# A change to a kernel

A Trainium2 kernel in raw Bass. Each change is traced through the code before it is run; then its result is given, and at the end why.

## The inputs

From the reference program:

~~~python
D_MODEL = 1024
BATCH = 1
SEQ = 1024
DEPTH = 1
DEC_BATCH = 8
DEC_SEQ = 4
PAST_LEN = 2048
PAGE_SIZE = 128
DH = 64
NSA_H = 8
NSA_KVH = 2
NSA_R = NSA_H // NSA_KVH
CMP_L = 32
CMP_S = 16
CMP_HID = 128
SEL_L = 64
SEL_N = 16
WIN = 512
SSD_H = 8
SSD_P = 64
SSD_INNER = SSD_H * SSD_P
SSD_G = 2
SSD_N = 64
SSD_CONV = 4
SSD_CONV_DIM = SSD_INNER + 2 * SSD_G * SSD_N
SSD_CHUNK = 128
DIL_PAIRS = ((128, 1), (512, 4), (2048, 16))
DIL_HG = 4
DIL_H = DIL_HG * len(DIL_PAIRS)
MEM_LEN = 256
MEM_H = 4
MEM_DH = 64
D_FF = 2816
FFN_CONV = 3
Q_BLOCK = 128
EPS = 1e-6
NEG = -1.0e30
FORCE_BONUS = 1.0e4
IN_SIZES = (NSA_H * DH, 6 * NSA_KVH * DH, 3 * NSA_H, SSD_INNER, SSD_CONV_DIM, SSD_H, 3 * DIL_H * DH, 3 * D_MODEL)
IN_COLS = sum(IN_SIZES)
kernel_name = 'hybrid_nsa_ssd_dilated_decoder_step'
~~~

The reference program's inputs, by name, type and shape:

~~~text
x_prompt: float32 [1, 1024, 1024]
x_sample: float32 [8, 4, 1024]
cache_nsa_kv: float32 [1, 160, 128, 4, 2, 64]
cache_nsa_win: float32 [1, 8, 512, 2, 2, 64]
state_ssm: float32 [1, 8, 8, 64, 64]
state_ssd_conv: float32 [1, 8, 3, 768]
cache_dil_w128: float32 [1, 8, 128, 2, 4, 64]
cache_dil_w512: float32 [1, 8, 512, 2, 4, 64]
cache_dil_w2048: float32 [1, 8, 2048, 2, 4, 64]
cache_mem_kv: float32 [1, 8, 256, 2, 4, 64]
state_ffn_conv: float32 [1, 8, 2, 5632]
page_table: int32 [8, 16]
mem_prompt: float32 [1, 256, 1024]
norm_g: float32 [1, 6, 1024]
w_in: float32 [1, 1024, 7968]
nsa_pe: float32 [1, 2, 32, 64]
nsa_cmp_w1: float32 [1, 2, 2048, 128]
nsa_cmp_w2: float32 [1, 2, 128, 64]
ssd_conv_w: float32 [1, 4, 768]
ssd_conv_b: float32 [1, 768]
ssd_dt_bias: float32 [1, 8]
ssd_a_log: float32 [1, 8]
ssd_d: float32 [1, 8]
ssd_norm_g: float32 [1, 512]
w_br_a: float32 [1, 512, 1024]
w_br_b: float32 [1, 512, 1024]
w_br_c: float32 [1, 256, 1024]
w_out: float32 [1, 1024, 1024]
mem_norm_g: float32 [1, 1024]
w_mq: float32 [1, 1024, 256]
w_mkv: float32 [1, 1024, 512]
w_mo: float32 [1, 256, 1024]
ffn_w_up: float32 [1, 1024, 5632]
ffn_conv_w: float32 [1, 3, 5632]
ffn_conv_b: float32 [1, 5632]
ffn_w_down: float32 [1, 2816, 1024]
~~~

## The kernel

This version passes the check below. Parts that the changes do not touch are left out, as marked.

~~~python
from contextlib import ExitStack
import numpy as np
import concourse.bass as bass
from concourse import mybir
F32 = mybir.dt.float32
I32 = mybir.dt.int32
ALU = mybir.AluOpType
ACT = mybir.ActivationFunctionType
AX = mybir.AxisListType
P = 128
D = 1024
DK = D // P
SEQ = 1024
PT = SEQ // P
DB, DT = 8, 4
NS = DB * DT
TOK = SEQ + NS
# ... lines 18 to 22 left out
NSA_H, KVH, NSA_R = 8, 2, 4
CMP_L, CMP_S, HID = 32, 16, 128
SEL_L, SEL_N = 64, 16
WIN = 512
SH, SP, SG, SN = 8, 64, 2, 64
# ... lines 28 to 34 left out
DFF = 2816
FFK = DFF // P
# ... lines 37 to 54 left out
DCOL = 2 * DH + 4
# ... lines 56 to 65 left out
    def sb(self, name, shape, dt=F32):
        return self.stack.enter_context(self.nc.sbuf_tensor(f"{self.name}_{name}", shape, dt))
    def ps(self, name, shape):
        return self.stack.enter_context(self.nc.psum_tensor(f"{self.name}_{name}", shape, F32))
    def sem(self, name):
        self.sems.append(self.nc.alloc_semaphore(f"{self.name}_{name}"))
        return self.sems[-1]
def clear(nc, pool):
    for sem in Stage.used:
# ... lines 75 to 84 left out
        self.pe, self.act, self.dve, self.pool, self.sp = pe, act, dve, pool, sp
# ... lines 86 to 115 left out
class Dense:
    RING = 4
    def __init__(self, nc, st, u_T, ins, proj, graw, parts):
# ... lines 119 to 122 left out
        self.ps = [st.ps(f"ps{i}", [P, 512]) for i in range(2)]
        self.w_in = [st.sem("w0_in"), st.sem("w1_in")]
        self.product = st.sem("product")
# ... lines 126 to 155 left out
    def load(self, sp, i):
        kind, a, n = self.parts[i]
        if kind == "proj":
            sp.dma_start(self.view(i), self.w_k[:, :, a:a + n]).then_inc(self.w_in[i % 2], 16)
        else:
            for x in range(2):
                m, b = divmod(a + x, 3)
                sp.dma_start(self.view(i)[:, :, x, :], self.w_gate[:, :, b, m * P:(m + 1) * P]).then_inc(self.w_in[i % 2], 16)
# ... lines 164 to 166 left out
        rows, cols = self.shape(u)
# ... lines 168 to 186 left out
    def lane(self, n_units, on_act=(0,), ready=None, settle=True):
# ... lines 188 to 190 left out
        def pe_program(pe):
            for u in range(lo, hi):
# ... lines 193 to 195 left out
                if j == 0:
                    pe.wait_ge(self.w_in[i % 2], self.landed[i])
# ... lines 198 to 217 left out
                mm.then_inc(self.product, 1)
                yield
        def copy_out(eng, copy, sides):
            for u in range(lo, hi):
                for _ in range(DK - 1):
                    yield
                if u % 2 in sides:
                    rows, cols = self.shape(u)
                    eng.wait_ge(self.product, u + 1)
# ... lines 227 to 232 left out
                    copy(self.ob[0:rows, u % ring, 0:cols], self.ps[u % 2][0:rows, 0:cols]).then_inc(self.copied[u % 2], 1)
# ... lines 234 to 238 left out
        def sp_program(sp):
# ... lines 240 to 244 left out
            for u in range(lo, hi):
                i, j = self.units[u]
                if j == 1 and i + 1 < len(parts):
                    if i >= 1:
                        sp.wait_ge(self.product, self.first[i])
# ... lines 250 to 259 left out
def front_lanes(nc, st, ins, outs, u_T, x_rows, ident, ident_in, copied):
    RING = 4
# ... lines 262 to 271 left out
    rows = junk[:, :].rearrange("p (t c) -> p t c", c=cols)
    ps = st.ps("ps", [P, 4, P])
    gain_in, gain_turned, gain_ready = st.sem("gain_in"), st.sem("gain_turned"), st.sem("gain_ready")
    x_in, w_in = [st.sem(f"x_in{i}") for i in range(RING)], st.sem("w_in")
    squared, meaned, rooted, scaled = st.sem("squared"), st.sem("meaned"), st.sem("rooted"), st.sem("scaled")
    turned, product, kv_copied, stored = st.sem("turned"), st.sem("product"), st.sem("kv_copied"), st.sem("stored")
# ... lines 278 to 298 left out
    def pe_memory(pe):
        yield from pe_tiles(pe, second)
        pe.wait_ge(w_in, 16)
        pe.wait_ge(copied, 2 * own)
        for t in range(MEM // P):
# ... lines 304 to 310 left out
            mm.then_inc(product, 1)
# ... lines 312 to 336 left out
    def act_memory(act):
        act.dma_start(w[:, :, :], ins["w_mkv"][0].rearrange("(k p) n -> p k n", p=P)).then_inc(w_in, 16)
# ... lines 339 to 363 left out
    def dve_memory(dve):
        yield from dve_tiles(dve, second)
        for t in range(MEM // P):
            for k in range(DK - 1):
                yield
            dve.wait_ge(product, t + 1)
# ... lines 370 to 389 left out
def cache_moves(ins, proj, outs):
# ... lines 391 to 417 left out
    for name, w in (("nsa_win", WIN), ("dil128", 128)):
        src = ins["cache_nsa_win" if name == "nsa_win" else f"cache_dil_w{w}"]
# ... lines 420 to 426 left out
def copies_lane(moves, moved):
    def act_program(act):
        for target, source in moves:
            act.dma_start(target, source).then_inc(moved, 16)
            yield
    return Lane(len(moves), act=act_program)
def nsa_prompt_lane(nc, st, ins, proj, kc_T, vc, oa_T, ident):
# ... lines 434 to 492 left out
    def blocks(i):
# ... lines 494 to 570 left out
        before = []
# ... lines 572 to 584 left out
    def copy_group(eng, group, out, src):
        eng.wait_ge(turned, group + 1)
        if group % 2 == 0:
            eng.copy(out, src).then_inc(copied[0], 1)
        else:
            eng.tensor_copy(out, src).then_inc(copied[1], 1)
# ... lines 591 to 603 left out
    def act_program(act):
# ... lines 605 to 618 left out
        def take_out(s):
            r, i = steps[s]
            act.wait_ge(pv, group0[s + 1] - group0[0])
            act.copy(oa[:, r, i * P:(i + 1) * P], O[s % 2][:, :]).then_inc(out_made, 1)
# ... lines 623 to 635 left out
    def dve_program(dve):
# ... lines 637 to 651 left out
        def shift(s):
# ... lines 653 to 656 left out
            if i >= 4:
                dve.tensor_tensor(t[:, :, 0:4:2], t[:, :, 0:4:2], t[:, :, 1:4:2], ALU.max).then_inc(topped, 1)
                dve.wait_ge(topped, sum(x >= 4 for _, x in steps[0:s + 1]))
            dve.tensor_scalar(neg[:, s % 3, :, 1:3], t[:, :, 0:4:2], -1.0e20, -(DH ** -0.5), ALU.max, ALU.mult)
            dve.tensor_scalar(neg[:, s % 3, :, 0:1], t[:, :, 4:5], -1.0e20, -(DH ** -0.5), ALU.max, ALU.mult).then_inc(shifted, 1)
        def weight(s):
            r, i = steps[s]
            dve.wait_ge(exped, 6 * (s + 1))
            gate = eg[:, i, :].rearrange("p (g x) -> p g x", g=KVH)[:, :, 3 * r:3 * r + 3]
            dve.scalar_tensor_tensor(rs[:, s % 3], sums[:, s % 3], 1.0e-30, gate, ALU.max, ALU.mult).then_inc(inverted, 1)
# ... lines 667 to 753 left out
def dil_prompt_lane(nc, st, ins, proj, o_dil, od_T, ident):
# ... lines 755 to 808 left out
    FIRST_PREP, NP = 2, len(preps)
# ... lines 810 to 888 left out
    def copy_group(eng, group, out_, src):
        eng.wait_ge(turned, group + 1)
        if group % 2 == 0:
            eng.copy(out_, src).then_inc(copied[0], 1)
        else:
            eng.tensor_copy(out_, src).then_inc(copied[1], 1)
# ... lines 895 to 1002 left out
    def sp_program(sp):
# ... lines 1004 to 1028 left out
        for s, _ in pairs:
            n, t = divmod(s, PT)
            if s == 0:
                sp.wait_ge(turned, prep_group[0, NP - 1] + 1)
# ... lines 1033 to 1039 left out
            if t == FIRST_PREP + NP and n + 2 < NR:
                sp.wait_ge(turned, prep_group[n + 1, NP - 1] + 1)
# ... lines 1042 to 1048 left out
def compress_lane(nc, st, ins, proj, kc_T, vc, ident, written):
# ... lines 1050 to 1053 left out
    rows = st.sb("rows", [P, 2, CMP_S, cols])
# ... lines 1055 to 1061 left out
    gate = st.sb("gate", [P, 2, KVH, P])
# ... lines 1063 to 1086 left out
    def sp_program(sp):
        def load(n, part):
            if n >= 2:
                sp.wait_ge(packs, n - 1)
            for j in part:
                page = sp.value_load(pages[0:1, n * NPAGES + j:n * NPAGES + j + 1],
                                     min_val=0, max_val=ins["cache_nsa_kv"].shape[1] - 1)
                src = ins["cache_nsa_kv"][0, bass.ds(page, 1)].rearrange("o (c l) s h d -> (o c) l (s h d)", l=CMP_S)
                sp.dma_start(rows[j * per_page:(j + 1) * per_page, n % 2], src[:, :, 0:cols]).then_inc(rows_in[n % 2], 16)
# ... lines 1096 to 1132 left out
    def pe_program(pe):
# ... lines 1134 to 1142 left out
        for n in range(seqs):
            m, blocks = size(n)
# ... lines 1145 to 1183 left out
    def copy_groups(eng, n, side):
        m = size(n)[0]
        for g in range(8):
            s, h, l0 = groups(g)
            if g % 2 == side:
# ... lines 1189 to 1192 left out
                (eng.copy if side == 0 else eng.tensor_copy)(dst, T[g % 2][:, :, 0:m]).then_inc(copied[side], 1)
            if g % 2:
                yield
    def act_program(act):
        yield
        for n in range(seqs):
            m, blocks = size(n)
# ... lines 1200 to 1207 left out
            for s in range(2):
                act.wait_ge(outs_copied, n * 2 + s + 1)
                dst, src = (kc_T[n, :, 0:blocks], out[:, 0, 0:blocks]) if s == 0 else (vc[n, 0:blocks, :], out[0:blocks, 1, :])
                act.dma_start(dst, src).then_inc(stored[s], 16)
# ... lines 1212 to 1214 left out
    def dve_program(dve):
# ... lines 1216 to 1221 left out
        for n in range(seqs):
            m, blocks = size(n)
            yield from copy_groups(dve, n, 1)
            for s in range(2):
# ... lines 1226 to 1228 left out
                dve.scalar_tensor_tensor(hid[:, s, :, 0:blocks], H[s][:, :, 0:blocks], bias[:, s:s + 1],
                                         gate[:, s, :, 0:blocks], ALU.add, ALU.mult).then_inc(acted, 1)
# ... lines 1231 to 1239 left out
def ssd(nc, ins, outs, proj, y_b, ident, beside):
# ... lines 1241 to 1244 left out
    with Stage(nc, "ssd") as st:
# ... lines 1246 to 1279 left out
        state = st.sb("state", [P, NH2 * SP])
# ... lines 1281 to 1297 left out
        def setup_pool(pool):
            pool.memset(small[:, :, :], 0.0).then_inc(zeroed, 1)
            pool.memset(x4[0:SCONV - 1, 0, :, :], 0.0).then_inc(zeroed, 1)
            pool.memset(state[:, :], 0.0).then_inc(zeroed, 1)
# ... lines 1302 to 1582 left out
        def act_chunk(act, n, slot, m, sample):
            act.wait_ge(bc_turned, n + 1)
            act.copy(bcT[:, :, 0:m], TS[:, 0:2 * P].rearrange("p (i j) -> p i j", i=2)[:, :, 0:m]).then_inc(bc_copied, 1)
# ... lines 1586 to 1610 left out
        def dve_chunk(dve, n, slot, m, sample):
# ... lines 1612 to 1627 left out
            if not sample:
                dve.wait_ge(st_made, n + 1)
                dve.tensor_tensor(v3(state[:, :], NH2), v3(state[:, :], NH2), wide(cs(P, slot, "dec"), SP), ALU.mult).then_inc(decayed, 1)
                dve.wait_ge(decayed, n + 1)
                dve.tensor_tensor(state[:, :], state[:, :], TS[:, 256:512], ALU.add).then_inc(st_updated, 1)
# ... lines 1633 to 1682 left out
        def last_pe(pe):
# ... lines 1684 to 1687 left out
            for b in range(DB + 2):
# ... lines 1689 to 1695 left out
                if b >= 1:
# ... lines 1697 to 1701 left out
                    src = new[:, a % 2, :] if a < DB else state[:, :]
# ... lines 1703 to 1715 left out
        def last_act(act):
            yield
            for b in range(DB + 1):
                act.wait_ge(s_turned, b + 1)
                act.copy(h_raw[:, b] if b < DB else last_rows[:, :, :], R[b % 2][:, 0:2, :]).then_inc(s_copied, 1)
# ... lines 1721 to 1735 left out
def nsa_sample_lane(nc, st, ins, proj, kc_T, vc, o_cmp, o_sel, o_win, ident):
    NB, BS = 2, DB // 2
# ... lines 1738 to 1824 left out
        rows = proj[t0:t0 + BS * DT, C_KV + 2 * P:C_KV + 6 * P].rearrange("x (i s c) -> x i s c", i=2, s=2)
# ... lines 1826 to 1909 left out
    def copy(dve, g, pairs):
        dve.wait_ge(turned, g + 1)
        for out_, src in pairs:
            mm = dve.tensor_copy(out_, src)
        mm.then_inc(copied[g % 2], 1)
# ... lines 1915 to 1926 left out
    def act_program(act):
# ... lines 1928 to 1966 left out
        act.wait_ge(stored, 16 * 3 * BS * KVH * NB)
# ... lines 1968 to 2304 left out
def branch_weights_lane(nc, st, proj, o_dil, lse, gates):
# ... lines 2306 to 2308 left out
    small_in, cleared, small, gated = st.sem("w_in"), st.sem("w_cleared"), st.sem("w_small"), st.sem("w_gated")
# ... lines 2310 to 2316 left out
    def sp_program(sp):
        yield
        sp.wait_ge(cleared, 1)
        for g in range(NG):
            for pair in range(2):
                src = o_dil[g, :, pair, 2 * DH:DCOL]
                sp.dma_start(stats[:, 0:PT, g, pair, :], src[0:SEQ].rearrange("(t p) c -> p t c", p=P)).then_inc(small_in, 16)
                sp.dma_start(stats[0:NS, PT, g, pair, :], src[SEQ:TOK]).then_inc(small_in, 16)
# ... lines 2325 to 2357 left out
def merge_branches(nc, ins, proj, graw, o_cmp, o_sel, o_win, oa_T, od_s, od_T, y_b, ident, lse, gates, o_T, mix_T, taps, w_out, w_out_in, early):
    n, NG, RING, BANKS = len(TILES), len(DIL), 4, 6
    third, half = TOK // 3, SEQ // 2
    HALVES = [(pair, x) for x in range(2) for pair in range(2)]
    K, NB = 3, DFF // P
# ... lines 2363 to 2368 left out
    with Stage(nc, "mix") as st:
# ... lines 2370 to 2372 left out
        d_T = st.sb("d_T", [P, 2, NG, half])
        d_in = st.sb("d_in", [NS, NG, 2, 2 * DH])
        wb = st.sb("wb", [P, 2, OK, P])
        tap_raw = st.sb("tap_raw", [2 * NB, K + 1, P])
        gate = st.sb("gate", [P, 2, 3, TOK])
# ... lines 2378 to 2382 left out
        parts_T = [d_T[:, 0], d_T[:, 1], gate[:, 1, :, 0:half], gate[:, 1, :, half:SEQ]]
# ... lines 2384 to 2387 left out
        w_in = [st.sem("w_in0"), st.sem("w_in1")]
# ... lines 2389 to 2394 left out
        def load_block(sp, m):
            s = m % 2
            for b, (lo, hi) in enumerate(ranges):
                if b == 0:
                    for g in range(KVH):
                        sp.dma_start(wb[g * DH:(g + 1) * DH, s, lo:hi, :], w_a[g, :, :, m * P:(m + 1) * P]).then_inc(w_in[s], 16)
                else:
                    sp.dma_start(wb[:, s, lo:hi, :], branches[b][:, :, m * P:(m + 1) * P]).then_inc(w_in[s], 16)
                sp.dma_start(gate[:, s, b, :], graw[b, m * P:(m + 1) * P, :]).then_inc(g_in[s], 16)
# ... lines 2404 to 2409 left out
        with nc.Block() as block:
            @block.sync
            def _(sp):
                def load_d_T(i):
                    pair, x = HALVES[i]
                    for g in range(NG):
                        sp.dma_start(parts_T[i][:, g, :], od_T[g, pair, :, x * half:(x + 1) * half]).then_inc(dT_landed[i], 16)
# ... lines 2417 to 2440 left out
            def _(pe):
# ... lines 2442 to 2450 left out
                def turn(u, x):
                    if x < n:
                        m = TILES[x][1]
                        pe.wait_ge(y_landed[x % RING], 16 * (x // RING + 1))
                        blocks, rows = [y_in[0:m, x % RING, k * P:(k + 1) * P] for k in range(4)], m
                    elif x == n:
                        pe.wait_ge(summed_d, 5)
                        blocks, rows = [d_in[:, 0, k, :] for k in range(2)], NS
                    elif x == n + 1:
                        pe.wait_ge(summed_a, 5)
                        blocks, rows = [a_r[:, r, :] for r in range(NSA_R)], NS
                    else:
                        pe.wait_ge(tap_in, 16 * (K + 1))
                        blocks, rows = [tap_raw[:, k, :] for k in range(K + 1)], 2 * NB
                    for i, block_ in enumerate(blocks):
                        mm = pe.transpose(B4[u % BANKS][:, i, 0:rows], block_, ident[0:rows, 0:rows])
                    mm.then_inc(turned, 1)
                for u, (kind, x) in enumerate(UNITS[:U0]):
# ... lines 2469 to 2473 left out
                for m in range(DK):
                    s = m % 2
                    pe.wait_ge(w_in[s], 64 * (m // 2 + 1))
                    for c in range(3):
                        for b, (lo, hi) in enumerate(ranges):
# ... lines 2479 to 2485 left out
            def _(act):
                for i, o in enumerate((o_cmp, o_sel, o_win)):
# ... lines 2488 to 2493 left out
                for x, (k0, k, r0, m) in enumerate(places):
# ... lines 2495 to 2498 left out
                    act.copy(o_T[:, k0:k0 + k, r0:r0 + m], B4[bank_of("turn", x)][:, 0:k, 0:m]).then_inc(copied, 1)
                act.wait_ge(turned, n + 3)
                act.copy(taps[:, :, :], B4[bank_of("turn", n + 2)][:, 0:K + 1, 0:2 * NB]).then_inc(copied, 1)
                for m in range(DK):
                    s = m % 2
                    act.wait_ge(g_in[s], 48 * (m // 2 + 1))
                    for b in range(3):
                        act.activation(gate[:, s, b, :], gate[:, s, b, :], ACT.Sigmoid).then_inc(gated, 1)
            @block.vector
            def _(dve):
# ... lines 2509 to 2523 left out
                for m in range(DK):
                    s = m % 2
                    dve.wait_ge(gated, 3 * (m + 1))
                    for c in range(3):
                        cols = slice(c * third, (c + 1) * third)
                        out, i = mix_T[:, m, cols], 3 * m + c
                        for b in range(3):
# ... lines 2531 to 2534 left out
                            dve.tensor_tensor(out if b == 0 else part[:, i % 2, b - 1, :], gate[:, s, b, cols],
# ... lines 2536 to 2542 left out
            def _(pool):
                clear(nc, pool)
                def total(i):
# ... lines 2546 to 2550 left out
                    pool.tensor_tensor(o_T[:, 8 + pair, x * half:(x + 1) * half], parts_T[i][:, 0, :], parts_T[i][:, 2, :],
# ... lines 2552 to 2564 left out
def project_down(nc, lhs_T, weight, gain_row, x_rows, out_rows, ident, rows_out):
# ... lines 2566 to 2568 left out
    ORDER = ([("P1", p) for p in range(PAIRS)] + [("P2", 0), ("P2", 1), ("P2", 2), ("samples", 0), ("P2", 3)]
# ... lines 2570 to 2572 left out
    def after(m, p=PAIRS - 1):
        return ORDER.index((m, p)) + 1
    with Stage(nc, "down") as st:
# ... lines 2576 to 2587 left out
        w_in = {(b, i): st.sem(f"{b}_in{i}") for b, ends in cuts.items() for i in range(len(ends) - 1)}
        product, folded, totalled = st.sem("product"), st.sem("folded"), st.sem("totalled")
# ... lines 2590 to 2620 left out
        with nc.Block() as block:
            @block.sync
            def _(sp):
                for b, ends in cuts.items():
                    j = int(b[2]) - 1
                    for i in range(len(ends) - 1):
                        k = slice(ends[i], ends[i + 1])
                        sp.dma_start(w[:, k, HALF * j:HALF * (j + 1)], w_k[:, k, HALF * j:HALF * (j + 1)]).then_inc(w_in[b, i], 16)
# ... lines 2629 to 2635 left out
                sp.wait_ge(product, after("P3"))
# ... lines 2637 to 2646 left out
            def _(pe):
                def half_product(bank, lhs, rhs, p, start):
                    for k in range(KH):
                        mm = pe.matmul(bank[:, :], lhs[:, k, P * p:P * (p + 1)], rhs[:, k, :], start=(start and k == 0), stop=(k == KH - 1), skip_group_check=not start)
                    mm.then_inc(product, 1)
                for i in range(len(cuts["B11"]) - 1):
                    pe.wait_ge(w_in["B11", i], 16)
                    for k in range(cuts["B11"][i], cuts["B11"][i + 1]):
                        for p in range(PAIRS):
                            mm = pe.matmul(X[p][:, :], A("A11")[:, k, P * p:P * (p + 1)], B("B11")[:, k, :], start=(k == 0), stop=(k == KH - 1))
                            if k == KH - 1:
                                mm.then_inc(product, 1)
                for i in range(len(cuts["B21"]) - 1):
                    pe.wait_ge(w_in["B21", i], 16)
                for p in range(3):
                    half_product(Y[p], A("A12"), B("B21"), p, True)
                pe.wait_ge(w_in["B12", 0], 16)
                pe.wait_ge(w_in["B22", 0], 16)
# ... lines 2665 to 2668 left out
                mm.then_inc(product, 1)
# ... lines 2670 to 2699 left out
            def _(act):
# ... lines 2701 to 2708 left out
                for p in range(PAIRS):
                    act.wait_ge(product, after("P1", p))
                    act.copy(top[:, p, 0, :], X[p][:, :]).then_inc(held1, 1)
                act.wait_ge(product, after("samples", 0))
# ... lines 2713 to 2715 left out
                for p in range(PAIRS):
                    act.wait_ge(product, after("P5", p))
                    act.copy(kept(0, p), quarters(later_bank(p)[:, :])).then_inc(held5, 1)
                for p in range(PAIRS):
                    act.wait_ge(product, after("P3", p))
                    act.copy(kept(1, p), quarters(later_bank(p)[:, :])).then_inc(held53, 1)
# ... lines 2722 to 2725 left out
                for p in range(PAIRS):
                    act.wait_ge(product, after("P4", p))
                    act.copy(bottom(p)[:, 0, :], later_bank(p)[:, :]).then_inc(held4, 1)
# ... lines 2729 to 2732 left out
            def _(dve):
# ... lines 2734 to 2736 left out
                def corner(p):
                    dve.wait_ge(held1, p + 1)
                    dve.wait_ge(product, after("P2", p))
                    y = Y[0] if p == 3 else Y[p]
                    dve.tensor_tensor(top[:, p, 0, :], top[:, p, 0, :], y[:, :], ALU.add).then_inc(c11, 1)
                def scale(i, total, out, src, gains):
# ... lines 2743 to 2746 left out
                    dve.scalar_tensor_tensor(out, src, ss[:, 3, i:i + 1], gains, ALU.mult, ALU.mult).then_inc(scaled, 1)
# ... lines 2748 to 2758 left out
                dve.wait_ge(product, after("P1"))
# ... lines 2760 to 2762 left out
                dve.wait_ge(product, after("samples", 0))
# ... lines 2764 to 2771 left out
                dve.wait_ge(product, after("P5"))
# ... lines 2773 to 2776 left out
                for p in range(PAIRS):
                    dve.wait_ge(held53, p + 1)
                    dve.wait_ge(product, after("P6", p))
# ... lines 2780 to 2784 left out
                for p in range(PAIRS):
                    dve.wait_ge(held4, p + 1)
                    dve.wait_ge(product, after("P7", p))
# ... lines 2788 to 2801 left out
def load_up(eng, ins, w, w_in, m, slot):
    w_up = ins["ffn_w_up"][0].rearrange("(k p) (a n) -> p k a n", p=P, a=2)
    for a in range(2):
        eng.dma_start(w[:, slot, :, a, :], w_up[:, :, a, bass.ds(m * P, P)]).then_inc(w_in[slot], 16)
def ffn_up(nc, ins, outs, u_T, g_T, w, w_in, taps, ident, moved, rows_out):
    quarter, half = TOK // 4, TOK // 2
    KH = DK // 2
    K = 3
    pad = K - 1
    seg = DT + pad
    s0 = pad + SEQ
    width = s0 + DB * seg
    conv = width - pad
    tail = pad + DB * pad
    NB = DFF // P
    cut = SEQ - 3 * quarter
    ORDER = [(p, x) for p in ("P1", "P2", "P6", "P7", "P5", "P3", "P4") for x in range(2)]
    NP = len(ORDER)
    ADDS = ("C11 0", "C11 1", "U 0", "U 1", "V 0", "V 1", "C22 0", "C22 1", "C22 s", "W 0", "W 1",
            "C12 0", "C12 1", "C12 s", "C21 0", "C21 1")
# ... lines 2822 to 2827 stand in the diff
        S = st.sb("S", [P, 3, KH, P])
        T = st.sb("T", [P, 3, KH, half])
        h = st.sb("h", [P, 2, 2, width])
# ... lines 2831 to 2842 stand in the diff
        silu, multiplied, aside = st.sem("silu"), st.sem("multiplied"), st.sem("aside")
        packed, last_turned, last_copied = st.sem("packed"), st.sem("last_turned"), st.sem("last_copied")
        last_rows = u_T[0:tail].rearrange("p k t -> p (k t)")[:, 0:2 * NB * P]
        windows = []
# ... lines 2847 to 2855 stand in the diff
            return n_of(it, slot, NA, NA + ADDS.index(name) + 1)
        def A(slot, i, j):
            return w[:, slot, KH * j:KH * (j + 1), i, :]
        def B(i, j, x):
            return u_T[:, KH * i:KH * (i + 1), half * j + quarter * x:half * j + quarter * (x + 1)]
        def t_of(i, x):
# ... lines 2862 to 2864 left out
        def parts_of(n, a):
            out = g_T[:, bass.ds(n, 1), :].rearrange("p o t -> p (o t)")
            return ((out[:, 0:SEQ], c[:, a, 0:SEQ]),
                    (out[:, SEQ:TOK].rearrange("p (b t) -> p b t", t=DT), segments(c[:, a, :])[:, :, 0:DT]))
        def n_of(it, slot, per, add=0):
            return it * (2 * per) + (per * slot + add)
# ... lines 2871 to 2884 stand in the diff
            @block.tensor
            def _(pe):
                last_reader = dict(P2="C11", P6="U", P5="V", P7="W", P3="C12", P4="C21")
                operands = dict(P1=(lambda slot: A(slot, 0, 0), lambda x: B(0, 0, x)), P2=(lambda slot: A(slot, 0, 1), lambda x: B(1, 0, x)),
                                P6=(lambda slot: S[:, 0], lambda x: t_of(1, x)), P7=(lambda slot: S[:, 1], lambda x: B(0, 1, x)),
                                P5=(lambda slot: A(slot, 1, 0), lambda x: t_of(0, x)), P3=(lambda slot: S[:, 2], lambda x: B(1, 1, x)),
                                P4=(lambda slot: A(slot, 1, 1), lambda x: t_of(2, x)))
# ... lines 2892 to 2898 stand in the diff
                            pe.wait_ge(held, n_of(it, slot, 2, 1 + y))
                        else:
                            name = f"{last_reader[q]} {'s' if q == 'P3' and y == 1 else y}"
                            pe.wait_ge(summed, added(it, slot, name) - (NA if i < RING else 0))
                        if p in weights_made:
                            pe.wait_ge(S_made, n_of(it, slot, 4, weights_made[p]))
                        if p in inputs_made:
                            pe.wait_ge(T_made, inputs_made[p][x])
                        lhs, rhs = operands[p]
                        for k in range(KH):
# ... lines 2909 to 2921 stand in the diff
                pe.wait_ge(summed, NA + NA * NB)
                for g in range(NB // 2):
                    if g >= 4:
                        pe.wait_ge(last_copied, g - 3)
                    for i in range(4):
                        a, n = divmod(4 * g + i, NB)
# ... lines 2928 to 2930 left out
            def _(act):
                def hold(it, slot):
                    act.wait_ge(summed, added(it, slot, "C12 s") - NA)
                    for x in range(2):
                        act.wait_ge(product, n_of(it, slot, NP, after("P1", x)))
                        act.copy(kept[:, 0, x, :], bank("P1", x)[:, 0:quarter]).then_inc(held, 1)
                def gate(it, slot):
# ... lines 2938 to 2947 stand in the diff
                    gate(it, 0)
                    hold(it + 1, 0)
                    gate(it, 1)
                hold(NB // 2 - 1, 1)
                for slot in range(2):
                    gate(NB // 2 - 1, slot)
                for g in range(NB // 2):
                    act.wait_ge(last_turned, g + 1)
                    act.copy(last_rows[:, g * 4 * P:(g + 1) * 4 * P], ps[g % 4][0:tail, :]).then_inc(last_copied, 1)
            @block.vector
# ... lines 2958 to 2968 stand in the diff
                    dve.wait_ge(packed, n_of(it, slot, 2, 2))
                    for x in range(2):
                        dve.wait_ge(held, n_of(it, slot, 2, 1 + x))
                        made(it, slot, "P2", x)
                        at = pad + quarter * x
                        add(h[:, slot, 0, at:at + quarter], kept[:, 0, x, :], bank("P2", x)[:, 0:quarter])
# ... lines 2975 to 2977 left out
                def second_half(it, slot, a, p):
                    row = h[:, slot, a, :]
                    for x in range(2):
                        made(it, slot, p, x)
                        at, n = pad + half + quarter * x, quarter if x == 0 else cut
                        add(row[:, at:at + n], kept[:, 0, x, 0:n], bank(p, x)[:, 0:n])
                    add(segments(row)[:, :, pad:seg], kept[:, 0, 1, cut:quarter].rearrange("p (b t) -> p b t", t=DT),
                        bank(p, 1)[:, cut:quarter].rearrange("p (b t) -> p b t", t=DT))
                def second_sums(it, slot):
# ... lines 2987 to 2995 left out
                    for x in range(2):
                        made(it, slot, "P4", x)
                        dve.wait_ge(summed, added(it, slot, f"W {x}"))
                        at = pad + quarter * x
                        add(h[:, slot, 1, at:at + quarter], kept[:, 1, x, :], bank("P4", x)[:, 0:quarter])
                def convolve(it, slot, a):
                    row, out = h[:, slot, a, :], c[:, a, 0:conv]
                    base = 12 + 3 * a
                    if a == 0:
                        n = it * 2 + slot
                        for i in range(2):
                            dve.tensor_copy(now[:, :, i:i + 1], taps[:, :, bass.ds(n + i * NB, 1)]).then_inc(now_copied, 1)
                        dve.wait_ge(st_copied, n_of(it, slot, 1, 2))
                        dve.wait_ge(summed, added(it, slot, "C21 1"))
                        dve.wait_ge(now_copied, n_of(it, slot, 2, 2))
                        dve.wait_ge(multiplied, n_of(it, slot, 2, 2))
                    dve.tensor_scalar(out, row[:, 0:conv], now[:, 0, a:a + 1], now[:, K, a:a + 1],
                                      ALU.mult, ALU.add).then_inc(convolved, 1)
                    for k in range(1, K):
                        dve.wait_ge(convolved, n_of(it, slot, 6, base + k))
                        dve.scalar_tensor_tensor(out, row[:, k:k + conv], now[:, k, a:a + 1], out,
                                                 ALU.mult, ALU.add).then_inc(convolved, 1)
                def gate(it, slot):
                    dve.wait_ge(convolved, n_of(it, slot, 6, 18))
                    for i, (out, cs) in enumerate(parts_of(it * 2 + slot, 0)):
                        dve.wait_ge(gated, n_of(it, slot, 2, 1 + i))
                        dve.tensor_tensor(out, out, cs, ALU.mult).then_inc(silu, 1)
                def both(now_at, before):
# ... lines 3024 to 3026 left out
                    gate(*before)
                    second_sums(*now_at)
                    states(*now_at)
                dve.sem_inc(st_copied, 1)
                dve.sem_inc(convolved, 12)
                dve.sem_inc(summed, NA)
# ... lines 3033 to 3036 left out
                for x in range(2):
                    dve.tensor_tensor(B(0, 1, x), B(1, 1, x), B(0, 1, x), ALU.subtract).then_inc(T_made, 1)
                dve.wait_ge(T_made, 4)
                for x in range(2):
                    dve.tensor_tensor(t_of(2, x), B(1, 0, x), t_of(1, x), ALU.subtract).then_inc(T_made, 1)
# ... lines 3042 to 3048 stand in the diff
                both((NB // 2 - 1, 1), (NB // 2 - 1, 0))
                for a in range(2):
                    convolve(NB // 2 - 1, 1, a)
                gate(NB // 2 - 1, 1)
            @block.gpsimd
# ... lines 3054 to 3060 stand in the diff
                    pool.tensor_tensor(A(slot, 1, 0), A(slot, 1, 0), A(slot, 1, 1), ALU.add).then_inc(S_made, 1)
                    pool.wait_ge(S_made, n + 2)
                    pool.tensor_tensor(S[:, 0], A(slot, 1, 0), A(slot, 0, 0), ALU.subtract).then_inc(S_made, 1)
                    pool.wait_ge(S_made, n + 3)
                    pool.tensor_tensor(S[:, 2], A(slot, 0, 1), S[:, 0], ALU.subtract).then_inc(S_made, 1)
                def pack(it, slot):
                    pool.wait_ge(summed, added(it, slot, "C21 1"))
                    out = last[:, :, bass.ds(it * 2 + slot, 1), :].rearrange("p a o r -> p a (o r)")
                    pool.tensor_copy(out[:, :, 0:pad], h[:, slot, :, SEQ:SEQ + pad]).then_inc(packed, 1)
                    pool.tensor_copy(out[:, :, pad:tail].rearrange("p a (b r) -> p a b r", r=pad),
                                     h[:, slot, :, s0:width].rearrange("p a (b r) -> p a b r", r=seg)[:, :, :, DT:seg]).then_inc(packed, 1)
                def gate(it, slot):
                    for i, (out, cs) in enumerate(parts_of(it * 2 + slot, 1)):
                        pool.wait_ge(silu, n_of(it, slot, 2, 1 + i))
                        pool.tensor_tensor(out, out, cs, ALU.mult).then_inc(multiplied, 1)
                pool.sem_inc(packed, 4)
                pool.sem_inc(multiplied, 2)
                for slot in range(2):
                    pool.memset(h[:, slot, :, 0:pad], 0.0).then_inc(ready, 1)
                weights(0, 0)
                with pool.Fori(0, NB // 2 - 1) as it:
# ... lines 3082 to 3084 left out
                    gate(it, 0)
                    weights(it + 1, 0)
                    pack(it, 1)
                    gate(it, 1)
                weights(NB // 2 - 1, 1)
                for slot in range(2):
                    pack(NB // 2 - 1, slot)
                    gate(NB // 2 - 1, slot)
def load_memory(eng, ins, out, b, half, sem):
    src = ins["cache_mem_kv"][0, b].rearrange("(k j) s h d -> j k s (h d)", j=P)
    eng.dma_start(out, src[:, :, half, :]).then_inc(sem, 16)
def tail(nc, ins, g_T, u_T, up_w, up_in, w_out_in, keys_in, x_first, mem_kv, x_rows, x2, gain_cols, gain_rows, ident):
    HD, MT, RING, C = DG * DH, MEM // P, 5, D // 4
    SCALE = DH ** -0.5
    mix_T, w_out, SLOT = g_T[:, 0:DK, :], g_T[:, DK:2 * DK, 0:D], 2 * DK
    with Stage(nc, "tail") as st:
# ... lines 3101 to 3135 left out
        x_x = g_T[:, SLOT + RING, 0:C]
# ... lines 3137 to 3159 left out
        def slot(t):
            return g_T[:, SLOT + t % RING, 0:D]
# ... lines 3162 to 3219 left out
        def raw_keys(b):
            return g_T[:, SLOT + 1 + b // 2, b % 2 * MT * HD:(b % 2 + 1) * MT * HD].rearrange("p (t c) -> p t c", t=MT)
# ... lines 3222 to 3233 left out
        def copy_keys(eng, copy, side):
            for b in range(DB):
                if b % 2 == side:
                    eng.wait_ge(turned_k, b + 1)
                    copy(keys_of(b).rearrange("d (a k) -> d a k", k=P), ps_d[:, 4 * side:4 * side + 4, :]).then_inc(copied_k[side], 1)
                yield
        def k_act(act):
            return copy_keys(act, act.copy, 1)
# ... lines 3242 to 3318 left out
        def x_act(act):
            def square(i, out, src):
                act.activation(out, src, ACT.Square, accum_out=ss_x[:, 0, i:i + 1]).then_inc(squared_x, 1)
# ... lines 3322 to 3342 left out
            act.copy(px_T, T_c[:, :, :]).then_inc(copied_p, 1)
            yield
            act.wait_ge(valued, 1)
            for h in range(DG):
                blk, r = h // 2, slice(h % 2 * DH, (h % 2 + 1) * DH)
                mm = act.copy(o_s[r, blk, :].rearrange("d (b t) -> d b t", t=DT),
# ... lines 3349 to 3359 left out
        def x_dve(dve):
# ... lines 3361 to 3372 left out
            def columns(i, out, src):
                dve.wait_ge(turned_x, i + 1)
                gains = g_col[:, i, :].rearrange("p (c x) -> p x c", x=2).unsqueeze(3).broadcast_to([P, 2, 4, NS])
                return dve.tensor_tensor(out.rearrange("p (c x) j -> p x c j", x=2), src.rearrange("p x (c j) -> p x c j", j=NS), gains, ALU.mult)
# ... lines 3377 to 3393 left out
            for h in range(DG):
                blk, r = h // 2, slice(h % 2 * DH, (h % 2 + 1) * DH)
# ... lines 3396 to 3481 left out
        def b_act(act):
            for t in range(PT):
# ... lines 3484 to 3496 left out
                act.copy(q_T[:, t % 2], T_b[:, 0:2, :]).then_inc(copied_b, 1)
# ... lines 3498 to 3538 left out
        def c_pe(pe):
            for t in range(PT):
# ... lines 3541 to 3546 left out
                for blk in range(2):
                    for half in range(2):
                        r = slice(half * DH, (half + 1) * DH)
                        mm = pe.matmul(S[half][:, blk * MEM:(blk + 1) * MEM], q_T[r, t % 2, blk, :], k_T[r, blk, :], start=True, stop=True)
# ... lines 3551 to 3556 left out
                for half in range(2):
                    pe.wait_ge(copied_c, group_c(t, half))
# ... lines 3559 to 3594 left out
        def c_act(act):
            for t in range(PT):
# ... lines 3597 to 3611 left out
                act.copy(probs_T[:, 4:8, :], T_c[:, :, :]).then_inc(copied_c, 1)
# ... lines 3613 to 3616 left out
                act.copy(o_T[:, t % 2], T_c[:, 0:2, :]).then_inc(copied_c, 1)
# ... lines 3618 to 3718 left out
def decoder_step(nc, ins, outs):
# ... lines 3720 to 3728 left out
    moved = nc.alloc_semaphore("caches_moved")
    const = Stage(nc, "const")
    ident = const.sb("ident", [P, P])
# ... lines 3732 to 3781 left out
    with Stage(nc, "feed") as part:
        g_T = part.sb("g_T", [P, FFK, TOK])
# ... lines 3784 to 3788 left out
        def early_rows(eng):
            eng.dma_start(g_T[:, 2 * DK + 5, 0:D // 4], x_s.rearrange("t (c j) -> c t j", c=4)).then_inc(x_first[1], 16)
            eng.dma_start(g_T[:, 2 * DK, 0:D], x_rows(0)).then_inc(x_first[0], 16)
# ... lines 3792 to 3806 left out
    with nc.Block() as block:
# ... lines 3808 to 3811 left out
        def _(act):
            act.wait_ge(moved, 16 * (len(moves) + len(kept) + len(LATE) * (DFF // P // 2)))
# ... lines 3814 to 3882 left out
    arrays, ins, outs = {}, {}, {}
# ... lines 3884 to 3886 left out
        ins[name] = nc.dram_tensor(name, a.shape, mybir.dt.from_np(a.dtype), kind="ExternalInput").ap()
# ... lines 3888 to 3892 left out
~~~

## The check

Each version is built for the chip and then run in the instruction-level simulator with its race detector on. The run must end, and the outputs must be finite and agree with the reference within bounds. A version can fail by a data race, a semaphore race, a deadlock, NaN or inf, wrong values, a read of memory that it has not written, or a refusal by the build. The simulator fills memory that was never written with NaN and refuses most reads of bytes that still belong to an earlier tile.

## Change 1, to the kernel above

~~~diff
--- before.py
+++ after.py
@@ -2822,6 +2822,8 @@
     NA = len(ADDS)
     RING = 7
     TURNS = NB // 2 - 1
+    BLOCKS = P // (DB * pad)
+    GROUPS = -(-2 * NB // BLOCKS)
     def after(p, x):
         return NP + ORDER.index((p, x)) + 1
     with Stage(nc, "ffn") as st:
@@ -2831,12 +2833,13 @@
         c = st.sb("c", [P, 2, width])
         kept = st.sb("kept", [P, 2, 2, quarter])
         now = st.sb("now", [P, K + 1, 2])
-        state = st.sb("state", [DB * pad, 2, 2, P])
         last = st.sb("last", [P, 2, NB, tail])
+        hist = st.sb("hist", [P, 2 * NB, DB * pad])
         ps = [st.ps(f"ps{i}", [P, 512]) for i in range(RING)]
-        st_ps = st.ps("st_ps", [P, 2, DB * pad])
+        st_ps = st.ps("st_ps", [P, 4 * P])
         ready = st.sem("ready")
-        product, st_turned, st_copied = st.sem("product"), st.sem("state_turned"), st.sem("state_copied")
+        product, st_copied = st.sem("product"), st.sem("state_copied")
+        old_in, old_turned, old_copied = st.sem("old_in"), st.sem("old_turned"), st.sem("old_copied")
         T_made, S_made = st.sem("T_made"), st.sem("S_made")
         held, summed = st.sem("held"), st.sem("summed")
         now_copied, convolved, gated = st.sem("now_copied"), st.sem("convolved"), st.sem("gated")
@@ -2847,9 +2850,17 @@
         for r in LATE:
             old, new = (a.rearrange("l b r s h d -> (l b) r (s h d)") for a in (ins[f"cache_dil_w{r}"], outs[f"dil{r}_sample"]))
             windows.append((new[:, 0:r - DT, :], old[:, DT:r, :], (r - DT) // TURNS))
-        state_d = ins["state_ffn_conv"][0].rearrange("b r (a n) -> (b r) a n", a=2)
-        def load_state(q, m, slot):
-            q.dma_start(state[:, slot], state_d[:, :, bass.ds(m * P, P)]).then_inc(w_in[slot], 16)
+        state_d = ins["state_ffn_conv"][0].rearrange("b r (n c) -> (b r) n c", c=P)
+        state = g_T[:, NB - 1, 0:GROUPS * P].rearrange("p (g c) -> p g c", c=P)
+        old_of = hist[:, :, :].rearrange("p (a n) r -> p a n r", a=2)
+        def load_states(q):
+            for b in range(BLOCKS):
+                rows, blocks = slice(b * DB * pad, (b + 1) * DB * pad), range(b, 2 * NB, BLOCKS)
+                q.dma_start(state[rows, 0:len(blocks)], state_d[:, b::BLOCKS, :]).then_inc(old_in, 16)
+        def turned_groups(half):
+            return range(4) if half == 0 else range(4, GROUPS)
+        def rows_of(g):
+            return min(BLOCKS, 2 * NB - g * BLOCKS) * DB * pad
         def bank(p, x):
             return ps[ORDER.index((p, x)) % RING]
         def added(it, slot, name):
@@ -2871,14 +2882,11 @@
         with nc.Block() as block:
             @block.sync
             def _(sp):
-                for slot in range(2):
-                    load_state(sp, slot, slot)
+                load_states(sp)
                 with sp.Fori(0, NB // 2 - 1) as it:
                     for slot in range(2):
                         sp.wait_ge(product, n_of(it, slot, NP, 2 * NP))
-                        sp.wait_ge(st_turned, n_of(it, slot, 1, 1))
                         load_up(sp, ins, w, w_in, it * 2 + 2 + slot, slot)
-                        load_state(sp, it * 2 + 2 + slot, slot)
                 sp.wait_ge(last_copied, NB // 2)
                 sp.dma_start(outs["ffn_conv_prompt"][0, 0], last_rows[0:pad, :]).then_inc(rows_out, 16)
                 sp.dma_start(outs["ffn_conv_sample"][0].rearrange("b r n -> (b r) n"), last_rows[pad:tail, :]).then_inc(rows_out, 16)
@@ -2892,7 +2900,7 @@
                 weights_made = dict(P6=3, P3=4)
                 inputs_made = dict(P6=(2, 4), P7=(5, 6), P4=(7, 8))
                 def block_products(it, slot):
-                    pe.wait_ge(w_in[slot], it * 48 + 48)
+                    pe.wait_ge(w_in[slot], it * 32 + 32)
                     for i, (p, x) in enumerate(ORDER):
                         q, y = ORDER[(i + RING) % NP]
                         if q == "P1":
@@ -2909,13 +2917,20 @@
                             mm = pe.matmul(bank(p, x)[:, 0:quarter], lhs(slot)[:, k, :], rhs(x)[:, k, :],
                                            start=(k == 0), stop=(k == KH - 1))
                         mm.then_inc(product, 1)
-                    pe.wait_ge(st_copied, n_of(it, slot, 1, 1))
+                def turn_states(half):
+                    if half:
+                        pe.wait_ge(old_copied, 1)
+                    for i, g in enumerate(turned_groups(half)):
+                        m = rows_of(g)
+                        mm = pe.transpose(st_ps[:, i * P:i * P + m], state[0:m, g, :], ident[0:m, 0:m])
+                    mm.then_inc(old_turned, 1)
+                pe.sem_inc(product, NP)
+                pe.wait_ge(old_in, 16 * BLOCKS)
+                for slot in range(2):
+                    block_products(0, slot)
+                    turn_states(slot)
+                with pe.Fori(1, NB // 2) as it:
                     stand(pe, aside)
-                    for a in range(2):
-                        mm = pe.transpose(st_ps[:, a, :], state[:, slot, a, :], ident[0:DB * pad, 0:DB * pad])
-                    mm.then_inc(st_turned, 1)
-                pe.sem_inc(product, NP)
-                with pe.Fori(0, NB // 2) as it:
                     for slot in range(2):
                         block_products(it, slot)
                 pe.wait_ge(packed, 4 + 2 * NB)
@@ -2938,10 +2953,22 @@
                     act.wait_ge(convolved, n_of(it, slot, 6, 12 + 3))
                     for out, cs in parts_of(it * 2 + slot, 0):
                         act.activation(out, cs, ACT.Sigmoid).then_inc(gated, 1)
+                def take_states(half):
+                    act.wait_ge(old_turned, half + 1)
+                    n = sum(rows_of(g) for g in turned_groups(half))
+                    act.copy(hist[:, :, :].rearrange("p n r -> p (n r)")[:, half * 4 * P:half * 4 * P + n], st_ps[:, 0:n]).then_inc(old_copied, 1)
                 for out, src, n in windows:
                     act.dma_start(out[:, n * TURNS:, :], src[:, n * TURNS:, :]).then_inc(moved, 16)
                 hold(0, 0)
-                with act.Fori(0, TURNS) as it:
+                take_states(0)
+                for out, src, n in windows:
+                    act.dma_start(out[:, 0:n, :], src[:, 0:n, :]).then_inc(moved, 16)
+                hold(0, 1)
+                take_states(1)
+                gate(0, 0)
+                hold(1, 0)
+                gate(0, 1)
+                with act.Fori(1, TURNS) as it:
                     for out, src, n in windows:
                         act.dma_start(out[:, bass.ds(it * n, n), :], src[:, bass.ds(it * n, n), :]).then_inc(moved, 16)
                     hold(it, 1)
@@ -2958,11 +2985,11 @@
             def _(dve):
                 def add(out, a, b):
                     dve.tensor_tensor(out, a, b, ALU.add).then_inc(summed, 1)
-                def states(it, slot):
+                def states(it, slot, half=1):
                     dve.wait_ge(packed, n_of(it, slot, 2, 2))
-                    dve.wait_ge(st_turned, n_of(it, slot, 1, 1))
+                    dve.wait_ge(old_copied, half + 1)
                     dve.tensor_copy(h[:, slot, :, s0:width].rearrange("p a (b r) -> p a b r", r=seg)[:, :, :, 0:pad],
-                                    st_ps[:, :, :].rearrange("p a (b r) -> p a b r", r=pad)).then_inc(st_copied, 1)
+                                    old_of[:, :, bass.ds(it * 2 + slot, 1), :].rearrange("p a o (b r) -> p a (o b) r", r=pad)).then_inc(st_copied, 1)
                 def made(it, slot, p, x):
                     dve.wait_ge(product, n_of(it, slot, NP, after(p, x)))
                 def first_sums(it, slot):
@@ -3042,7 +3069,7 @@
                 dve.wait_ge(ready, 2)
                 first_sums(0, 0)
                 second_sums(0, 0)
-                states(0, 0)
+                states(0, 0, 0)
                 with dve.Fori(0, NB // 2 - 1) as it:
                     both((it, 1), (it, 0))
                     both((it + 1, 0), (it, 1))
@@ -3054,7 +3081,7 @@
             def _(pool):
                 clear(nc, pool)
                 def weights(it, slot):
-                    pool.wait_ge(w_in[slot], it * 48 + 48)
+                    pool.wait_ge(w_in[slot], it * 32 + 32)
                     pool.wait_ge(product, n_of(it, slot, NP, after("P3", 1) - NP))
                     n = n_of(it, slot, 4)
                     pool.tensor_tensor(S[:, 1], A(slot, 0, 0), A(slot, 1, 0), ALU.subtract).then_inc(S_made, 1)
~~~

### Trace

**Step 1. Hunks in order.**
- Constants: `BLOCKS = P // (DB * pad)` = 128/16 = 8, and `GROUPS` = ceil(44/8) = 6.
- Buffers: the SBUF tensor `state` goes, `hist` [128, 44, 16] comes. `st_ps` grows to [128, 512], a full bank. `st_turned` goes; `old_in`, `old_turned`, `old_copied` come.
- `state` becomes a view of `g_T[:, 21, 0:768]`; `load_states`, `turned_groups`, `rows_of` and `old_of` are new.
- SP: one `load_states` at the start; no state load or `st_turned` wait in the loop.
- PE: the `w_in` step goes from 48 to 32; the `st_copied` wait leaves `block_products`; trip 0 is peeled with `turn_states(slot)` after each block; `stand` now runs once per loop trip.
- ACT: `take_states` is new; trip 0 is peeled, and the loop starts at 1.
- DVE: `states` waits on `old_copied` and reads `old_of`; the first call passes half 0.
- Pool: `w_in` step 32.

**Step 2. Do the state loads cover what the transposes read?** `state_d` is [16, 44, 128]. For b = 0..3, `b::8` gives 6 blocks; for b = 4..7 it gives 5. Block n = 8g + b lands at partitions 16b..16b+15, group g. Groups 0 to 4 have 128 rows; group 5 has `min(8, 44 - 40) * 16` = 64 rows, filled by b = 0..3. `state[0:m, g, :]` reads only those, after `pe.wait_ge(old_in, 16 * BLOCKS)` = 128, which is all eight DMAs at 16 each. No unwritten byte is read.

**Step 3. Do the columns land in the right place in `hist`?** Transposing group g gives column 16b + r, so the flat position is 128g + 16b + r = 16n + r. Half 0 is groups 0..3, 512 columns, copied to `hist` 0..511. Half 1 is groups 4 and 5, 128 + 64 = 192 columns, copied to 512..703, and 44 * 16 = 704. `old_of` takes block a*22 + n, which matches the old `(a n)` split with offset m*P. The values are right. Half 0 holds blocks 0..31, so block 0 and block 22 for `states(0, 0, 0)` are both there.

**Step 4. Does the `g_T` row collide with other use?** Row 21 is written by `parts_of(n, 0)` only at n = 21, the last slot. ACT's Sigmoid for it follows `take_states(1)` in ACT's own stream, which waits for `old_turned` 2. DVE and Pool come after via `gated` and `silu`. The earlier users, `early_rows` and `x_x`, belong to the code before this stage; how that stage closes is left out.

**Step 5. `w_in` counts.** `load_up` makes two DMAs of 16, so 32 per trip. The waits are 32 at it = 0, 64 at it = 1 and 352 at it = 10. The reload still waits for `product` 28it + 14slot + 28, exactly what PE reaches after that block given its initial 14. These counts agree.

**Step 6. PSUM reuse of `st_ps`.** PE's half 1 overwrites columns that ACT copies in half 0; `pe.wait_ge(old_copied, 1)` orders that. Half 1 is turned once, so no later reuse occurs. The 512-column fp32 tile is 2 KiB, one bank, and TensorE transposes and a ScalarE read are legal there. DVE no longer touches that bank.

**Step 7. The `stand` call and `moved`.** The body of `stand` is left out, so its change from 22 calls to 10 cannot be judged. The windows' copies are one tail, one peeled and nine looped, 11 each, as the final wait on `moved` expects.

**Step 8. First block by hand: can ACT and PE meet at half 0?** PE runs `block_products(0, 0)`, then `turn_states(0)`. ACT does `hold(0, 0)`, then waits in `take_states(0)` for `old_turned` 1. Within the block PE needs, for i = 7 to 13, the readers of `ORDER[0..6]`: P1 0, P1 1 (`held` 1, 2), P2 (C11), P6 (U) and P7 0 (`"W 0"`). DVE runs `first_sums(0, 0)` and `second_sums(0, 0)` back to back, with no ACT `gate` between. All are supplied, PE finishes, ACT copies, and `states(0, 0, 0)` passes.

**Step 9. Second block: does the same hold at half 1?** ACT's order is now `hold(0, 1)`, `take_states(1)`, `gate(0, 0)`. `take_states(1)` waits for `old_turned` 2, which PE raises only in `turn_states(1)`, after all of `block_products(0, 1)`. In that block at i = 13, `ORDER[(13 + 7) % 14]` = `ORDER[6]` = ("P7", 0). Its `last_reader` is "W", so PE waits for `summed` to reach `added(0, 1, "W 0")`, with no NA deduction since 13 >= 7.

**Step 10. Who makes `"W 0"` of (0, 1)?** DVE's `both((0, 1), (0, 0))` ends with the printed `gate(*before)`, `second_sums(*now_at)`, `states(*now_at)`. The question is whether W is already made in `first_sums`. Its unseen remainder is three lines, room for the U loop. `ADDS` puts V, then C22, before W, and C22 with its "s" part is the three adds of `second_half`, defined after `first_sums`. `second_sums` has nine unseen lines before the C21 loop that waits on `W {x}`. So W 0 belongs to `second_sums(0, 1)`, after `gate(0, 0)`.

**Step 11. What does DVE `gate(0, 0)` wait for?** `dve.wait_ge(gated, n_of(0, 0, 2, 1))`, which is `gated` >= 1. The only printed increments of `gated` are in ACT's `gate`, and targets starting at 1 leave no initial credit. ACT's `gate(0, 0)` stands behind `take_states(1)`. The ring is therefore:
- ACT `take_states(1)` waits for PE `turn_states(1)`;
- PE is held at i = 13 for W 0 of (0, 1);
- DVE must pass `gate(0, 0)` first, and waits for `gated`;
- `gated` comes from ACT after `take_states(1)`.

Before the change ACT went from `hold(0, 1)` straight to `gate(0, 0)`, so this edge did not exist. Each engine's waits are in its own program order, so no timing avoids it.

**Step 12. Weighing.** Layout, counts and bank reuse hold up. The cycle among ACT, PE and DVE in trip 0, slot 1 is met on every schedule, before any output of this stage. It rests on W being summed in `second_sums`, which the printed order of `ADDS` and the line counts support strongly. The forecast is a deadlock.

Verdict before the run: it deadlocks (chance of passing: 5 in 100).

### Result

The version deadlocked.

~~~text
DeadlockException: Deadlock detected!
simulate(): machine quiescent with 9 timeline(s) still parked — deadlock:
  Core 0: DVE waits for ACT, ACT waits for PE, PE waits for DVE.
  The program has branches, so an instruction said to be still to come may never run.
  Core 0: DVE is stuck at I-26602 (FusedRegOps, just before kernel.py:3049): ffn_gated (Sem122) is 0 and must be >= 1. ACT I-23734 (Activation, kernel.py:2955) would add 1, but comes 2 instructions after I-23732, where ACT is stuck; 11 more instructions would add to it.
  Core 0: ACT is stuck at I-23732 (TensorCopy, kernel.py:2959): ffn_old_turned (Sem114) is 1 and must be >= 2. PE I-23337 (Matmult, kernel.py:2925) would add 1, but comes 6 instructions after I-23330, where PE is stuck.
  Core 0: PE is stuck at I-23330 (EventSemaphore, just before kernel.py:2917): ffn_summed (Sem119) is 36 and must be >= 42. DVE I-24033 (TensorTensor, kernel.py:2987) adds 1 on each pass of its loop, and DVE is stuck in that loop at I-26602; 47 more instructions would add to it.
  Core 0: SP is stuck at I-26528 (FusedRegOps, just before kernel.py:2805): ffn_product (Sem111) is 41 and must be >= 42. PE I-23334 (Matmult, kernel.py:2917) would add 1, but comes 4 instructions after I-23330, where PE is stuck; 28 more instr
~~~

## Trying a fix

Step 11 found this ring: DVE has `ffn_gated` at 0, needing 1; ACT has `ffn_old_turned` at 1, needing 2; PE has `ffn_summed` at 36, needing `added(0, 1, "W 0")` = 42. A repair must let ACT run `gate(0, 0)` before `take_states(1)`.

~~~diff
--- before.py
+++ after.py
@@ -2965,6 +2965,6 @@
                     act.dma_start(out[:, 0:n, :], src[:, 0:n, :]).then_inc(moved, 16)
                 hold(0, 1)
+                gate(0, 0)
                 take_states(1)
-                gate(0, 0)
                 hold(1, 0)
                 gate(0, 1)
~~~

ACT's `gate(0, 0)` needs at most convolutions that follow `hold(0, 1)`. It frees DVE for W, then PE for `turn_states(1)`, and `take_states(1)` lets `states(0, 1)` pass. No count or space changes; `gate(0, 0)` writes row 0 of `g_T`, not row 21, where `state` lies. The left-out body of `stand`, now called less often, and the peeled loops could still hide a fault. A pass is likely. Chance of passing: 87 in 100.

The patched version passed the check.

The run confirms the repair in the simulator; the patched version was not run on a chip. The patch cures the fault: both waits stay and only their order changes. It gives up taking the second half of the states before the first gate, and no part of the change. The forecast's "convolutions that follow `hold(0, 1)`" leans on left-out lines of `both`. No run tested the peeled loops alone. The try's "A repair must let ACT run `gate(0, 0)` before `take_states(1)`" is too strict: calling `turn_states(1)` before `block_products(0, 1)` in PE's stream would also cut the ring, since its wait on `old_copied` is met by `take_states(0)` (not run).

## Why change 1 failed

The deciding rule comes from the code: each engine meets its waits in program order. Before the change ACT went from `hold(0, 1)` to `gate(0, 0)` with no wait for PE's whole block between them. A chip would hang too (not run): the Trainium skill's page on debugging hangs lists an unsatisfiable set of semaphore waits as a usual cause.

The trace in hindsight. The forecast was right, by the true cause. Steps 9 and 11 decided it.

Step 12 is false in "before any output of this stage": ACT has by then issued two rounds of `windows` copies into `outs`, the tail ones and `out[:, 0:n, :]`, ahead of `take_states(1)`.

Step 10 inferred W's place from left-out lines. The message bears it out: 36 is 16 of credit, 16 for block 0 and four sums of block 1, which reach only `"U 1"`, so `first_sums` ends with U and W lies beyond it.

Steps 4 and 7 leave the earlier users of the `g_T` row and the body of `stand` open. The patched version keeps both, which settles them only for the simulator.

To carry over. When a wait on another engine's work is put into an engine's stream, check whether that work needs, directly or through other engines, an increment that the waiting engine issues only afterwards.
